# A change to a kernel

A Trainium2 kernel in raw Bass. Each change is traced through the code before it is run; then its result is given, and at the end why.

## The inputs

From the reference program:

~~~python
D_MODEL = 1024
BATCH = 1
SEQ = 512
DEPTH = 1
ATT_HEADS = 8
ATT_HD = 64
ATT_W = ATT_HEADS * ATT_HD
IDX_HEADS = 4
IDX_HD = 64
TOPK_MAX = 256
QBLOCK = 128
GLA_HEADS = 4
GLA_DK = 64
GLA_DV = 128
GLA_W = GLA_HEADS * GLA_DV
GLA_GATE_RANK = 16
GLA_TAU = 16.0
GLA_CHUNK = 64
ROPE_THETA = 500000.0
ROT_DIM = ATT_HD // 4
NORM_EPS = 1e-6
NEG = -1e30
PROJ_SIZES = (
    ATT_W, ATT_W, ATT_W,
    IDX_HEADS * IDX_HD,
    IDX_HD,
    IDX_HEADS,
    ATT_W,
    GLA_HEADS * GLA_DK,
    GLA_HEADS * GLA_DK,
    GLA_W,
    GLA_GATE_RANK,
    GLA_W,
)
PROJ_TOTAL = sum(PROJ_SIZES)
kernel_name = "hymba_dsa_gla_sandwich_block"
_drawn_inputs = setup_inputs
def setup_inputs(seed: int = 0) -> dict:
    key = jax.random.key(seed)
    ks = jax.random.split(key, 9)
    x = jax.random.normal(ks[0], (BATCH, SEQ, D_MODEL), jnp.float32)
    positions = jnp.broadcast_to(jnp.arange(SEQ, dtype=jnp.int32)[None, :], (BATCH, SEQ))
    w_in = jax.random.normal(ks[1], (D_MODEL, PROJ_TOTAL), jnp.float32) * D_MODEL ** -0.5
    w_gla_gate_up = jax.random.normal(ks[2], (GLA_GATE_RANK, GLA_HEADS * GLA_DK), jnp.float32) * GLA_GATE_RANK ** -0.5
    b_gla_gate = 0.01 * jax.random.normal(ks[3], (GLA_HEADS * GLA_DK,), jnp.float32)
    gla_norm_w = 1.0 + 0.02 * jax.random.normal(ks[4], (GLA_DV,), jnp.float32)
    w_out = jax.random.normal(ks[5], (ATT_W + GLA_W, D_MODEL), jnp.float32) * (ATT_W + GLA_W) ** -0.5
    pre_norm_w = 1.0 + 0.02 * jax.random.normal(ks[6], (D_MODEL,), jnp.float32)
    post_norm_w = 1.0 + 0.02 * jax.random.normal(ks[7], (D_MODEL,), jnp.float32)
    return {"x": x, "positions": positions, "w_in": w_in, "w_gla_gate_up": w_gla_gate_up,
            "b_gla_gate": b_gla_gate, "gla_norm_w": gla_norm_w, "w_out": w_out,
            "pre_norm_w": pre_norm_w, "post_norm_w": post_norm_w}
def setup_inputs(seed=0):
    import zlib
    import numpy as np
    out = dict(_drawn_inputs(seed))
    spreads = {}
    factors = {'b_gla_gate': 8.0, 'gla_norm_w': 4.109, 'post_norm_w': 4.057}
    for name, (base, spread) in spreads.items():
        noise = np.random.default_rng([zlib.crc32(name.encode()), seed]).standard_normal(out[name].shape)
        drawn = base * np.exp(spread * noise) if base else spread * noise
        out[name] = __import__('jax').numpy.asarray(drawn.astype(out[name].dtype))
    for name, factor in factors.items():
        out[name] = (out[name] * factor).astype(out[name].dtype)
    return out
~~~

## The kernel

This version passes the check below. Parts that the changes do not touch are left out, as marked.

~~~python
from contextlib import ExitStack
import concourse.bass as bass
from concourse import mybir
P = 128
SEQ, D_MODEL = 512, 1024
TILES = SEQ // P
KT = D_MODEL // P
ATT_HEADS, ATT_HD = 8, 64
IDX_HEADS, IDX_HD = 4, 64
GLA_HEADS, GLA_DK, GLA_DV, GATE_RANK = 4, 64, 128, 16
ATT_W, GLA_W = ATT_HEADS * ATT_HD, GLA_HEADS * GLA_DV
HALF = ATT_HD // 4 // 2
# ... lines 13 to 17 left out
LEVELS = 7
# ... lines 19 to 28 left out
CHUNKS = [
# ... lines 30 to 38 left out
C_IDX, C_GQK, C_AQ, C_AK, C_AV, C_AGATE, C_GV, C_GGATE = range(8)
NC = len(CHUNKS)
# ... lines 41 to 43 left out
IDENT, CUM, REV, CAUSAL, FREQ, NCONST = 0, 128, 256, 384, 512, 520
GENERAL = [4, 5, 6]
GENERAL_LATE = [4, 5, 6, 0, 1]
OUT_BANKS = [2, 3]
# ... lines 48 to 50 left out
def units(tiles):
    return [(t, h) for t in tiles for h in range(ATT_HEADS)]
def schedule():
    groups = [(c, half, t) for c in range(NC) for half in range(2) for t in range(TILES)]
    fill = {g: [] for g in groups}
    def at(c, half, t, *steps):
        fill[(c, half, t)].extend(steps)
    for t in range(TILES):
        at(C_IDX + 1, 0, t // 2, ("idxT", t))
        at(C_IDX + 1, 1, t // 2, ("gz", t))
        at(C_GQK + 1, 0, t, ("rowT", C_GQK, t), ("cum", t))
        at(C_AQ + 1, 0, t, ("rowT", C_AQ, t))
        at(C_AK + 1, 0, t, ("rowT", C_AK, t))
        at(C_GV + 1, 0, t, ("kv", t))
# ... lines 65 to 71 stand in the diff
        at(*groups[first + n], step)
# ... lines 73 to 127 stand in the diff
    def take(key, bank):
        jobs[key] = (bank, used[bank])
        used[bank] += 1
    late = False
    for s in plan:
        if s[0] == "proj" and s[2] == 0:
            take(("proj", s[1], s[3]), s[3])
        elif s[0] in ("xT", "idxT", "score", "gz", "rowT", "cum", "pairs", "kv", "qk", "pT", "mixT"):
            if s[0] == "kv" and s[1] == TILES - 1:
                continue
            banks = GENERAL_LATE if late else GENERAL
            take(s, banks[ring % len(banks)])
            ring += 1
        elif s[0] == "glaout":
            banks = GENERAL_LATE if late else GENERAL
            for odd in range(2):
                take((*s, odd), banks[ring % len(banks)])
                ring += 1
# ... lines 146 to 156 stand in the diff
                 consts, level_masks, out):
    plan = schedule()
    jobs = psum_jobs(plan)
    UNITS = [s[1:] for s in plan if s[0] == "qk"]
    unit_no = {u: n for n, u in enumerate(UNITS)}
    PAIRS = [s[1:] for s in plan if s[0] == "pairs"]
    x_v = x.rearrange("b (t p) d -> (b t) p d", p=P)
    out_v = out.rearrange("b (t p) d -> (b t) p d", p=P)
    w_in_v = w_in.rearrange("(p k) n -> p k n", k=KT)
    w_out_v = w_out.rearrange("(p k) n -> p k n", k=KT)
    with ExitStack() as ctx:
        place = [(nc.sbuf_base + 63) // 32 * 32]
        def put(name, shape, dt=F32, offset=None):
# ... lines 170 to 172 left out
            at = place[0] if offset is None else offset
# ... lines 174 to 176 left out
        def sb(name, shape, dt=F32, offset=None):
            return put(name, shape, dt, offset)[0]
        def sem(name):
            return ctx.enter_context(nc.semaphore(name))
        cst = sb("cst", [P, NCONST])
        lvl = sb("lvl", [P, LEVELS, P], U8)
# ... lines 183 to 191 left out
        ssq = sb("ssq", [P, 4, TILES])
# ... lines 193 to 200 left out
        oss = sb("oss", [P, 5, TILES])
        pwr = sb("pwr", [P, 1])
        xm = sb("xm", [P, TILES, D_MODEL])
        hT_hi = sb("hT_hi", [P, KT, SEQ], F32R)
        hT_lo = sb("hT_lo", [P, KT, SEQ], F32R)
        w_hi = sb("w_hi", [P, 2, KT // 2, 512], F32R)
        w_lo = sb("w_lo", [P, 2, KT // 2, 512], F32R)
        raw = sb("raw", [P, 2, KT // 2, 512])
        aqT = sb("aqT", [P, 4, SEQ])
# ... lines 210 to 216 stand in the diff
        bT = sb("bT", [P, 2, SEQ], offset=idx_at + 8192)
        qi = sb("qi", [P, 2, SEQ], offset=idx_at + 12288)
        yout = sb("yout", [P, 2, D_MODEL], offset=idx_at)
        xre = sb("xre", [P, 2, D_MODEL], offset=idx_at + 8192)
        work, work_at = put("work", [P, 1152])
# ... lines 222 to 228 stand in the diff
        og = sb("og", [P, 2, 512], offset=lg_at)
        Pb, p_at = put("Pb", [P, 2, 512])
        lgt = sb("lgt", [P, TILES, 256], offset=p_at)
        pTb, pt_at = put("pTb", [P, 2, 512])
        rel = sb("rel", [P, 2, 512], offset=pt_at)
# ... lines 234 to 253 stand in the diff
        def raw_value(n):
            pieces = [len(CHUNKS[m // 2]) if m < 2 * NC else 1 for m in range(n % 2, n + 1, 2)]
            return 16 * sum(pieces)
        def wait_full(eng, key):
            b, n = jobs[key]
            eng.wait_ge(full[b], n + 1)
            return bank[b]
        def is_free(eng, key):
            b, n = jobs[key]
            if n > 0:
                eng.wait_ge(moved[b], n)
            return bank[b]
        def wait_moved(eng, key):
            b, n = jobs[key]
            eng.wait_ge(moved[b], n + 1)
        def half_done(eng, n):
            c, half = divmod(n, 2)
            if half == 0:
                eng.wait_ge(s["t_half"], c + 1)
            else:
                wait_full(eng, ("proj", c, TILES - 1))
# ... lines 275 to 280 left out
        def filled(key):
            return full[jobs[key][0]]
        def emptied(key):
            return moved[jobs[key][0]]
# ... lines 285 to 288 left out
        def _(sp):
            def load_weights(n):
                if n >= 2:
                    if n - 2 < 2 * NC:
                        sp.wait_ge(s["a_whi"], n - 1)
                        sp.wait_ge(s["v_wlo"], n - 1)
                    else:
                        sp.wait_ge(s["a_wo"], 2 * (n - 1 - 2 * NC))
                        sp.wait_ge(s["v_wo"], 2 * (n - 1 - 2 * NC))
                if n < 2 * NC:
                    c, half = divmod(n, 2)
                    col = 0
                    for first, width in CHUNKS[c]:
                        sp.dma_start(raw[:, n % 2, :, col:col + width],
                                     w_in_v[:, half * KT // 2:(half + 1) * KT // 2, first:first + width]
                                     ).then_inc(d_raw[n % 2], 16)
                        col += width
                else:
                    j = n - 2 * NC
                    sp.dma_start(raw[:, n % 2, :, :].rearrange("p k n -> p (k n)"),
# ... lines 309 to 320 stand in the diff
            sp.wait_ge(s["v_bias"], TILES - 1)
            sp.dma_start(postw[:, :], post_norm_w.partition_broadcast(P)).then_inc(d_post, 16)
            wait_moved(sp, ("glaout", TILES - 1, 1))
            for t in range(2):
                sp.dma_start(xre[:, t % 2, :], x_v[t]).then_inc(d_xre[t % 2], 16)
            for t in range(TILES):
                for n in range(2):
                    cols = slice(512 * n, 512 * (n + 1))
                    sp.wait_ge(s["v_y"], 2 * t + n + 1)
                    sp.dma_start(out_v[t][:, cols], yout[:, t % 2, cols]).then_inc(d_out[t % 2], 16)
                if t + 2 < TILES:
                    sp.dma_start(xre[:, t % 2, :], x_v[t + 2]).then_inc(d_xre[t % 2], 16)
            for n in range(2):
                sp.wait_ge(d_out[n], 16 * TILES)
        @block.tensor
        def _(pe):
            def xT(t, g):
# ... lines 338 to 344 stand in the diff
                    last = nc.tensor.transpose(b[:, P * j:P * (j + 1)], xm[:, t, k::KT], ident())
                last.then_inc(filled(("xT", t, g)), 1)
            def proj(c, half, t):
                n, w = 2 * c + half, WIDTH[c]
                b = bank[t]
                if t == 0:
# ... lines 351 to 357 stand in the diff
                    k = half * (KT // 2) + j
                    h_hi, h_lo = (a[:, k, P * t:P * (t + 1)] for a in (hT_hi, hT_lo))
                    v_hi, v_lo = (a[:, n % 2, j, 0:w] for a in (w_hi, w_lo))
                    nc.tensor.matmul(b[:, 0:w], h_hi, v_hi, start=(k == 0), stop=False)
                    nc.tensor.matmul(b[:, 0:w], h_hi, v_lo, start=False, stop=False)
                    last = nc.tensor.matmul(b[:, 0:w], h_lo, v_hi, start=False, stop=(k == KT - 1))
                if half == 1:
                    last.then_inc(full[t], 1)
                if half == 0 and t == TILES - 1:
                    last.then_inc(s["t_half"], 1)
            def idxT_(t):
                pe.wait_ge(s["g_rope"], t + 1)
                b = is_free(pe, ("idxT", t))
                for j in range(4):
                    last = nc.tensor.transpose(b[:, P * j:P * (j + 1)], idxrow[:, t, P * j:P * (j + 1)], ident())
                last.then_inc(filled(("idxT", t)), 1)
            def score(t, h):
# ... lines 375 to 378 left out
                lo = 64 * (h % 2)
                nc.tensor.matmul(b[:, 0:n], idxT[lo:lo + 64, h // 2, P * t:P * (t + 1)], idxT[lo:lo + 64, 2, 0:n],
                                 start=True, stop=True).then_inc(filled(("score", t, h)), 1)
            def gz(t):
                wait_moved(pe, ("idxT", t))
                if t == 0:
                    pe.wait_ge(d_small, 48)
                b = is_free(pe, ("gz", t))
                nc.tensor.matmul(b[:, 0:256], idxT[0:GATE_RANK, 3, P * t:P * (t + 1)], wup[:, :],
                                 start=True, stop=True).then_inc(filled(("gz", t)), 1)
            def rowT(c, t):
                src = row if c != C_GQK else grow
                if c == C_GQK:
                    wait_moved(pe, ("proj", c, t))
                else:
                    pe.wait_ge(s["g_rope"], TILES * (1 + (C_AQ, C_AK).index(c)) + t + 1)
                b = is_free(pe, ("rowT", c, t))
                for j in range(4):
                    last = nc.tensor.transpose(b[:, P * j:P * (j + 1)], src[:, t, P * j:P * (j + 1)], ident())
# ... lines 398 to 403 stand in the diff
                                     start=True, stop=True)
                nc.tensor.matmul(b[:, 256:512], cst[:, REV:REV + P], lg[:, t, :],
                                 start=True, stop=True).then_inc(filled(("cum", t)), 1)
            def pairs(lev, odd):
                key = ("pairs", lev, odd)
                pe.wait_ge(s["v_X"], 2 * (lev + 1))
                b = is_free(pe, key)
                for n in range(GLA_HEADS // 2 * TILES):
                    g, t = divmod(n, TILES)
                    x = X[64 * odd:64 * odd + 64, lev % 2, g, P * t:P * (t + 1)]
                    for part in range(1 if lev == 0 else 2):
                        a, c = (0, 64) if lev == 0 else (64 * part, 64 * part)
                        last = nc.tensor.matmul(b[64 * part:64 * part + 64, 64 * n:64 * (n + 1)],
                                                x[:, a:a + 64], x[:, c:c + 64], start=True, stop=True)
                last.then_inc(filled(key), 1)
            def kv(t):
# ... lines 420 to 422 left out
                wait_moved(pe, ("proj", C_GV, t))
                b = is_free(pe, ("kv", t))
                for h in range(GLA_HEADS):
                    lo = 64 * (h % 2)
                    last = nc.tensor.matmul(b[lo:lo + 64, P * (h // 2):P * (h // 2 + 1)],
# ... lines 428 to 430 left out
            def glaout(t):
# ... lines 432 to 437 left out
                for odd in range(2):
                    key = ("glaout", t, odd)
                    b = is_free(pe, key)
                    for h in range(odd, GLA_HEADS, 2):
                        lo, o = 64 * odd, b[:, P * (h // 2):P * (h // 2 + 1)]
                        last = nc.tensor.matmul(o, AT[:, h, t, :], gv[:, t, P * h:P * (h + 1)],
                                                start=True, stop=(t == 0))
                        if t > 0:
                            last = nc.tensor.matmul(o, qi[lo:lo + 64, h // 2, P * t:P * (t + 1)],
                                                    S[lo:lo + 64, t - 1, h // 2, :], start=False, stop=True)
                    last.then_inc(filled(key), 1)
            def qk_(t, h):
                n, lo = (t + 1) * P, 64 * (h % 2)
# ... lines 451 to 453 left out
                nc.tensor.matmul(b[:, 0:n], aqT[lo:lo + 64, h // 2, P * t:P * (t + 1)], akT[lo:lo + 64, h // 2, 0:n],
                                 start=True, stop=True).then_inc(filled(("qk", t, h)), 1)
            def pT(t, h):
# ... lines 457 to 459 left out
                for j in range(t + 1):
                    last = nc.tensor.transpose(b[:, P * j:P * (j + 1)], Pb[:, u % 2, P * j:P * (j + 1)], ident())
                last.then_inc(filled(("pT", t, h)), 1)
            def pv(t, h):
                u = unit_no[(t, h)]
                wait_moved(pe, ("pT", t, h))
                if h == 0:
                    wait_moved(pe, ("proj", C_AV, t))
                    is_free(pe, ("att", t))
                b = bank[O_BANK]
                for j in range(t + 1):
                    last = nc.tensor.matmul(b[:, 64 * h:64 * (h + 1)], pTb[:, u % 2, P * j:P * (j + 1)],
                                            av[:, j, 64 * h:64 * (h + 1)], start=(j == 0), stop=(j == t))
                if h == ATT_HEADS - 1:
                    last.then_inc(full[O_BANK], 1)
                else:
                    last.then_inc(s["t_pv"], 1)
            def mixT(t, g):
                pe.wait_ge(s["v_am"], t + 1)
                pe.wait_ge(s["v_gm"], GLA_HEADS * (t + 1))
                b = is_free(pe, ("mixT", t, g))
# ... lines 481 to 504 stand in the diff
            for step in plan:
                if step[0] in parts:
                    parts[step[0]](*step[1:])
        @block.scalar
        def _(act):
            act.dma_start(prew[:, :], pre_norm_w.rearrange("(p k) -> p k", k=KT)).then_inc(d_prew, 16)
            act.dma_start(pos[:, :], positions).then_inc(d_pos, 16)
            act.dma_start(wup[:, :], w_up).then_inc(d_small, 16)
            act.dma_start(bgate[:, :], b_gate.partition_broadcast(P)).then_inc(d_small, 16)
            act.dma_start(glaw[:, :], gla_norm_w.partition_broadcast(P)).then_inc(d_small, 16)
            def angles():
                act.wait_ge(s["v_ang"], 9)
# ... lines 517 to 521 left out
            def prep(n):
# ... lines 523 to 526 left out
                nc.scalar.activation(w_hi[:, n % 2, :, 0:w], raw[:, n % 2, :, 0:w], ACT.Copy).then_inc(s["a_whi"], 1)
            def xT(t, g):
                j = 2 * t + g
                wait_moved(act, ("xT", t, g))
                nc.scalar.activation(hT_hi[:, 4 * g:4 * g + 4, P * t:P * (t + 1)],
                                     row[:, j % 4, :].rearrange("p (k n) -> p k n", k=4),
                                     ACT.Copy).then_inc(s["a_hTh"], 1)
            def ssq_(t):
# ... lines 535 to 537 left out
                nc.scalar.activation(E[:, :, :].rearrange("p a b -> p (a b)"), xm[:, t, :], ACT.Square,
                                     accum_out=ssq[:, 0, t:t + 1]).then_inc(s["a_ssq"], 1)
            def evac(c, t):
# ... lines 541 to 581 left out
            def cum(t):
# ... lines 583 to 586 left out
                nc.scalar.activation(lg[:, t, :], b[:, 256:512], ACT.Exp, scale=1 / 16).then_inc(emptied(key), 1)
            def rowT(c, t):
                key = ("rowT", c, t)
                b = wait_full(act, key)[:, :].rearrange("p (k n) -> p k n", k=4)
                if c == C_GQK:
                    nc.scalar.activation(gqkT[:, 0:2, P * t:P * (t + 1)], b[:, 0:2, :], ACT.Copy, scale=GLA_DK ** -0.5)
                    nc.scalar.activation(gqkT[:, 2:4, P * t:P * (t + 1)], b[:, 2:4, :], ACT.Copy)\
                        .then_inc(emptied(key), 1)
                else:
                    dst = aqT if c == C_AQ else akT
                    nc.scalar.activation(dst[:, :, P * t:P * (t + 1)], b, ACT.Copy).then_inc(emptied(key), 1)
            def exp_level(lev):
                half = P // 2 >> lev
                e = E[:, :, :].rearrange("p g (n i) -> p (g n) i", i=2 * half)
                act.wait_ge(s["v_D"], lev + 1)
                nc.scalar.activation(e[:, :, 0:half], e[:, :, 0:half], ACT.Exp, scale=-1 / 16).then_inc(s["a_E"], 1)
# ... lines 603 to 608 stand in the diff
                exp_level(0)
            def level(lev):
                if lev + 1 < LEVELS:
                    exp_level(lev + 1)
            def pairs(lev, odd):
                if lev > 0:
                    return
                key = ("pairs", lev, odd)
                b = wait_full(act, key)
                act.wait_ge(s["g_init"], 4)
                nc.scalar.activation(AT[0:64, odd::2, :, 64:128],
                                     b[0:64, :].rearrange("p (g t n) -> p g t n", g=GLA_HEADS // 2, t=TILES),
                                     ACT.Copy).then_inc(emptied(key), 1)
            def qk_(t, h):
                u, n = unit_no[(t, h)], (t + 1) * P
                wait_moved(act, ("qk", t, h))
                nc.scalar.activation(Pb[:, u % 2, 0:n], Pb[:, u % 2, 0:n], ACT.Exp, bias=nmax[:, u:u + 1], scale=-1.0,
                                     accum_out=psums[:, u:u + 1]).then_inc(s["a_p"], 1)
            def pT(t, h):
# ... lines 628 to 633 left out
                nc.scalar.activation(pTb[:, u % 2, 0:n], b[:, 0:n], ACT.Copy).then_inc(emptied(key), 1)
            def glaout(t):
                wait_moved(act, ("glaout", t, 0))
                wait_moved(act, ("glaout", t, 1))
                for h in range(GLA_HEADS):
                    if GLA_HEADS * t + h > 0:
                        act.wait_ge(s["a_gsq"], GLA_HEADS * t + h)
                    nc.scalar.activation(E[:, 0, 0:P], og[:, t % 2, P * h:P * (h + 1)], ACT.Square,
                                         accum_out=gss[:, 0, GLA_HEADS * t + h:GLA_HEADS * t + h + 1])\
                        .then_inc(s["a_gsq"], 1)
# ... lines 644 to 650 stand in the diff
                nc.scalar.activation(w_hi[:, k // 4, k % 4:k % 4 + 2, :], src[:, :, 512:1024], ACT.Copy)\
# ... lines 652 to 668 stand in the diff
            for step in plan:
                if step[0] in parts:
                    parts[step[0]](*step[1:])
        @block.vector
        def _(dve):
            V = nc.vector
            def angles():
                a, turns, r, c = (ang[:, n, :, :] for n in range(4))
                magic = 1.5 * 2.0 ** 23
                steps = [
# ... lines 679 to 686 left out
                    lambda: V.tensor_scalar(r, r, PI_BELOW, -PI_BELOW, ALU.min, ALU.max),
                    lambda: V.scalar_tensor_tensor(c, r, -1.0, r, ALU.mult, ALU.min),
                    lambda: V.tensor_scalar(c, c, PI / 2, None, ALU.add),
                ]
                dve.wait_ge(d_pos, 16)
                dve.wait_ge(d_cst, 16)
                for n, step in enumerate(steps):
# ... lines 694 to 718 stand in the diff
                V.tensor_tensor(w_lo[:, n % 2, :, 0:w], raw[:, n % 2, :, 0:w], w_hi[:, n % 2, :, 0:w].bitcast(F32),
                                ALU.subtract).then_inc(s["v_wlo"], 1)
            def evac(c, t):
                if c not in (C_AGATE, C_GGATE):
                    return
                o = 0 if c == C_AGATE else ATT_W
                wait_moved(dve, ("proj", c, t))
                g = xm[:, t, o:o + 512]
                V.scalar_tensor_tensor(g, th[:, :], 1.0, g, ALU.add, ALU.mult).then_inc(s["v_gate"], 1)
            def cand(t):
                at = sum((u + 1) * P for u in range(1, t))
                return work[:, at:at + (t + 1) * P]
            def bias_of(t):
                if t == 0:
                    return cst[:, CAUSAL:CAUSAL + P]
                at = sum((u + 1) * P for u in range(1, t))
                return bias[:, at:at + (t + 1) * P]
            def score(t, h):
# ... lines 737 to 739 left out
                if h == 0:
                    V.tensor_scalar(dst, rel[:, i % 2, 0:n], wt, None, ALU.mult).then_inc(s["v_score"], 1)
                    return
                dve.wait_ge(s["v_score"], 5 * (t - 1) + h)
                V.scalar_tensor_tensor(dst, rel[:, i % 2, 0:n], wt, dst, ALU.mult, ALU.add).then_inc(s["v_score"], 1)
# ... lines 745 to 747 left out
                    V.tensor_tensor(dst, dst, cst[:, CAUSAL:CAUSAL + P], ALU.add).then_inc(s["v_score"], 1)
# ... lines 749 to 759 left out
                    V.tensor_scalar(bias_of(t), cand(t), TAKEN, NEG, ALU.is_gt, ALU.mult).then_inc(s["v_bias"], 1)
# ... lines 761 to 770 left out
            def qkdiag():
# ... lines 772 to 774 left out
                V.tensor_tensor(prod, grow[:, :, 0:256], grow[:, :, 256:512], ALU.mult).then_inc(s["v_qk"], 1)
# ... lines 776 to 779 left out
                V.tensor_scalar(qkd[:, 1, :], qkd[:, 0, :], GLA_DK ** -0.5, None, ALU.mult).then_inc(s["v_qk"], 1)
# ... lines 781 to 792 left out
            def qinter():
                wait_moved(dve, ("rowT", C_GQK, TILES - 1))
                dve.wait_ge(s["a_dec"], 2)
                V.tensor_tensor(qi[:, :, :], gqkT[:, 0:2, :], E[:, :, :], ALU.mult).then_inc(s["v_qi"], 1)
                diff(0)
            def level(lev):
# ... lines 799 to 805 left out
                V.tensor_tensor(x[:, :, 0:half], k[:, :, 0:half], e[:, :, 0:half], ALU.mult).then_inc(s["v_X"], 1)
                V.tensor_tensor(x[:, :, half:], q[:, :, half:], e[:, :, half:], ALU.mult).then_inc(s["v_X"], 1)
                if lev + 1 < LEVELS:
                    diff(lev + 1)
            def pairs(lev, odd):
# ... lines 811 to 816 left out
                for part in range(2):
                    at = slice(64 * part, 64 * part + 64)
                    last = V.copy_predicated(
# ... lines 820 to 823 left out
            def kv(t):
# ... lines 825 to 834 left out
                for g in range(2):
                    last = V.scalar_tensor_tensor(S[:, t, g, :], S[:, t - 1, g, :], dec[:, g, t:t + 1],
                                                  b[:, P * g:P * (g + 1)], ALU.mult, ALU.add)
                last.then_inc(emptied(key), 1)
            def glaout(t):
# ... lines 840 to 842 left out
                for odd in range(2):
                    key = ("glaout", t, odd)
                    b = wait_full(dve, key)
                    for h in range(odd, GLA_HEADS, 2):
                        n = GLA_HEADS * t + h
                        last = V.scalar_tensor_tensor(og[:, t % 2, P * h:P * (h + 1)], gv[:, t, P * h:P * (h + 1)],
# ... lines 849 to 851 left out
            def glafin(t):
# ... lines 853 to 868 left out
            def pT(t, h):
# ... lines 870 to 875 left out
                V.tensor_copy(pTb[:, u % 2, 0:n], b[:, 0:n]).then_inc(emptied(key), 1)
            def attfin(t):
                key = ("att", t)
                dve.wait_ge(s["a_p"], ATT_HEADS * (t + 1))
# ... lines 880 to 882 left out
                dve.wait_ge(s["v_gate"], t + 1)
                V.tensor_tensor(xm[:, t, 0:ATT_W], b[:, :], xm[:, t, 0:ATT_W], ALU.mult).then_inc(emptied(key), 1)
# ... lines 885 to 887 left out
                V.tensor_tensor(heads, heads, rinv[:, ATT_HEADS * t:ATT_HEADS * (t + 1)].unsqueeze(2)
                                .broadcast_to([P, ATT_HEADS, ATT_HD]), ALU.mult).then_inc(s["v_am"], 1)
            def wprep(j):
# ... lines 891 to 893 left out
                V.tensor_tensor(hT_lo[:, k:k + 2, :], src[:, :, 0:512], hT_hi[:, k:k + 2, :].bitcast(F32),
                                ALU.subtract).then_inc(s["v_wo"], 1)
                dve.wait_ge(s["a_wo"], 2 * j + 2)
                V.tensor_tensor(w_lo[:, k // 4, k % 4:k % 4 + 2, :], src[:, :, 512:1024],
                                w_hi[:, k // 4, k % 4:k % 4 + 2, :].bitcast(F32), ALU.subtract)\
                    .then_inc(s["v_wo"], 1)
            def mixT(t, g):
# ... lines 901 to 949 stand in the diff
                pool.wait_ge(s["g_rstd"], 1)
                G.tensor_tensor(ssq[:, 2, :], ssq[:, 1, :], pwr[:, :].broadcast_to([P, TILES]), ALU.pow)\
                    .then_inc(s["g_rstd"], 1)
                pool.wait_ge(s["g_rstd"], 2)
                G.tensor_scalar(ssq[:, 3, :], ssq[:, 2, :], 0.5, None, ALU.mult).then_inc(s["g_rstd"], 1)
            def rope(a, t):
                heads = a.shape[1]
# ... lines 957 to 964 left out
                G.tensor_tensor(by_cos, x4, cosd[:, t, :, :].rearrange("p a b -> p (a b)").unsqueeze(1)
                                .broadcast_to([P, heads, 2 * HALF]), ALU.mult).then_inc(s["g_ropet"], 1)
# ... lines 967 to 972 left out
            def evac(c, t):
                if c == C_IDX:
# ... lines 975 to 979 left out
                    G.tensor_copy(idxrow[:, t, 320:384], idxrow[:, t, 256:320]).then_inc(s["g_rope"], 1)
                elif c in (C_AQ, C_AK):
                    wait_moved(pool, ("proj", c, t))
                    rope(row[:, t, :].rearrange("p (h n) -> p h n", h=ATT_HEADS), t).then_inc(s["g_rope"], 1)
                elif c == C_GGATE:
                    pool.wait_ge(s["v_gate"], TILES + t + 1)
                    if t == 0:
                        pool.wait_ge(d_small, 48)
# ... lines 988 to 990 left out
            def level(lev):
                if lev > 0:
                    return
                pool.wait_ge(s["v_qk"], 3)
                for t in range(TILES - 1):
                    wait_moved(pool, ("rowT", C_GQK, t))
                    wait_moved(pool, ("cum", t))
                    k = grow[:, t, 256:512]
                    G.tensor_tensor(k, k, lg[:, t, :], ALU.mult).then_inc(s["g_kt"], 1)
            def glaout(t):
                n = GLA_HEADS * t
                pool.wait_ge(s["a_gsq"], n + GLA_HEADS)
                G.tensor_scalar(gss[:, 1, n:n + 4], gss[:, 0, n:n + 4], 1 / GLA_DV, EPS, ALU.mult, ALU.add)\
                    .then_inc(s["g_grs"], 1)
# ... lines 1005 to 1018 stand in the diff
def kernel(**inputs):
    import numpy as np
    import concourse.bacc as bacc
    from concourse.bass_utils import run_bass_kernel_spmd as run
    nc = bacc.Bacc("TRN2", target_bir_lowering=False, num_devices=1)
    i = np.arange(P)
    consts = np.zeros((P, NCONST), np.float32)
# ... lines 1026 to 1032 left out
    masks = np.stack([(far >> (LEVELS - 1 - lev) == 1) & (i[None, :] > i[:, None]) for lev in range(LEVELS)], 1)
# ... lines 1034 to 1040 left out
    for name, a in arrays.items():
        aps.append(nc.dram_tensor(name, a.shape, mybir.dt.from_np(a.dtype), kind="ExternalInput").ap())
# ... lines 1043 to 1045 left out
~~~

## The check

Each version is built for the chip and then run in the instruction-level simulator with its race detector on. The run must end, and the outputs must be finite and agree with the reference within bounds. A version can fail by a data race, a semaphore race, a deadlock, NaN or inf, wrong values, a read of memory that it has not written, or a refusal by the build. The simulator fills memory that was never written with NaN and refuses most reads of bytes that still belong to an earlier tile. The race detector takes semaphore waits and drains, with what follows from them, as order. Queue order serves between TensorE's matmuls and transposes, except in the row-tile case below; on another engine it does not order a compute instruction's write after an earlier compute instruction's read, whatever the distance. It also counts as data races, when nothing orders them, two engines on one PSUM bank and 32-partition quadrant, reads included; two matmuls from different row tiles of one tiling mode into one bank and quadrant; and two Pool instructions in which different Q7 cores both read or both write the same 16 partitions, the cores being counted from each operand's start partition. A wait on an engine's compute instruction covers its earlier compute instructions. Most reads of SBUF or PSUM bytes last written under another tensor's name are refused, padding included.

## Change 1, to the kernel above

~~~diff
--- before.py
+++ after.py
@@ -65,7 +65,8 @@
     for t in range(1, TILES):
         at(*groups[groups.index((C_IDX + 1, 0, 1)) + t], *[("score", t, h) for h in range(IDX_HEADS)])
     at(C_IDX + 1, 1, 2, ("logalpha",))
-    at(C_GQK + 1, 1, 0, ("qkdiag",), ("qinter",))
+    at(C_GQK + 1, 0, 0, ("qkdiag",))
+    at(C_GQK + 1, 0, 3, ("qinter",), ("level", 0))
     first = groups.index((C_IDX + 1, 1, 1))
     rounds = [("topk", t, r) for t in range(1, TILES) for r in range(ROUNDS)]
     for n, step in enumerate(rounds):
@@ -73,55 +74,52 @@
     first, last = groups.index((C_GQK + 1, 1, 1)), groups.index((C_GV, 0, 3))
     for n in range(2 * LEVELS):
         lev, odd = divmod(n, 2)
-        g = groups[first + n * (last - first) // (2 * LEVELS - 1)]
-        if odd == 0:
-            at(*g, ("level", lev))
-        at(*g, ("pairs", lev, odd))
+        g = first + n * (last - first) // (2 * LEVELS - 1)
+        if odd == 0 and lev > 0:
+            at(*groups[g - 2], ("level", lev))
+        at(*groups[g], ("pairs", lev, odd))
     first = groups.index((C_AV + 1, 0, 0))
     for n, u in enumerate(units(range(TILES - 1))):
         at(*groups[first + n], ("unit", *u))
     for t in range(2):
         at(NC - 1, 1, t + 1, ("glaout", t))
         at(NC - 1, 1, t + 2, ("glafin", t))
-    plan = [("xT", 0, 0), ("xT", 0, 1), ("prep", 0), ("xT", 1, 0), ("xT", 1, 1)]
+    at(NC - 1, 1, 0, ("wprep", 0))
+    at(NC - 1, 1, 2, ("wprep", 1))
+    plan = [("xT", 0, 0), ("xT", 0, 1), ("prep", 0), ("xT", 1, 0), ("ssq", 0), ("xT", 1, 1)]
     for c, half, t in groups:
         plan.append(("proj", c, half, t))
         n = 2 * c + half
         if n == 0:
-            plan += [[("prep", 1), ("xT", 2, 0), ("xT", 2, 1)], [("xT", 3, 0), ("xT", 3, 1)],
-                     [("angles",)], [("ssq", u) for u in range(TILES)]][t]
+            plan += [[("xT", 2, 0), ("prep", 1), ("ssq", 1), ("xT", 2, 1)], [("xT", 3, 0), ("ssq", 2), ("xT", 3, 1)],
+                     [("angles",), ("ssq", 3)], [("masks",)]][t]
         elif t == 0 and n < 2 * NC - 1:
             plan.append(("prep", n + 1))
         if half == 1:
             plan.append(("evac", c, t))
         plan += fill[(c, half, t)]
-    post = units([TILES - 1])
-    between = [[("wprep", 0)], [("wprep", 1)], [("glaout", 2), ("wprep", 2)], [("wprep", 3), ("glafin", 2)],
-               [("mixT", 0, 0), ("mixT", 0, 1), ("glaout", 3)], [("glafin", 3)], [("mixT", 1, 0), ("mixT", 1, 1)], []]
-    for u, steps in zip(post, between):
+    between = [[("glaout", 2), ("wprep", 2)], [("wprep", 3), ("glafin", 2)], [("glaout", 3), ("mixT", 0, 0), ("mixT", 0, 1)],
+               [("glafin", 3), ("mixT", 1, 0), ("mixT", 1, 1)], [("mixT", 2, 0), ("mixT", 2, 1)], [("outp", 0, 0)],
+               [("outp", 0, 1), ("fin", 0)], [("outp", 1, 0)]]
+    for u, steps in zip(units([TILES - 1]), between):
         plan.append(("unit", *u))
         plan += steps
-    plan += [("outp", 0), ("mixT", 2, 0), ("mixT", 2, 1), ("fin", 0), ("outp", 1), ("mixT", 3, 0), ("mixT", 3, 1),
-             ("fin", 1), ("outp", 2), ("fin", 2), ("outp", 3), ("fin", 3)]
-    out, made = [], []
-    def behind(k):
-        if 0 <= k - 1 < len(made):
-            out.append(("pT", *made[k - 1]))
-        if 0 <= k - 2 < len(made):
-            out.append(("pv", *made[k - 2]))
-            if made[k - 2][1] == ATT_HEADS - 1:
-                out.append(("attfin", made[k - 2][0]))
-    left = 2
+    plan += [("behind",), ("outp", 1, 1), ("fin", 1), ("behind",), ("outp", 2, 0), ("mixT", 3, 0), ("mixT", 3, 1),
+             ("outp", 2, 1), ("fin", 2), ("outp", 3, 0), ("outp", 3, 1), ("fin", 3)]
+    out, all_units, n = [], units(range(TILES)), 0
     for step in plan:
+        if step[0] not in ("unit", "behind"):
+            out.append(step)
+            continue
         if step[0] == "unit":
-            made.append(step[1:])
             out.append(("qk", *step[1:]))
-            behind(len(made) - 1)
-        else:
-            out.append(step)
-            if len(made) == TILES * ATT_HEADS and left:
-                behind(len(made) + 2 - left)
-                left -= 1
+        if 0 < n <= len(all_units):
+            out.append(("pT", *all_units[n - 1]))
+        if n > 1:
+            out.append(("pv", *all_units[n - 2]))
+            if all_units[n - 2][1] == ATT_HEADS - 1:
+                out.append(("attfin", all_units[n - 2][0]))
+        n += 1
     return out
 def psum_jobs(plan):
     jobs, used, ring = {}, [0] * 8, 0
@@ -146,11 +144,8 @@
         elif s[0] == "pv" and s[2] == 0:
             take(("att", s[1]), O_BANK)
         elif s[0] == "outp":
-            for n, b in enumerate(OUT_BANKS):
-                take(("outp", s[1], n), b)
-        if s[0] == "wprep":
-            if not late:
-                ring = 0
+            take(s, OUT_BANKS[s[2]])
+        if s == ("proj", NC - 1, 1, TILES - 1):
             late = True
     return jobs
 def layer_kernel(nc, x, positions, w_in, w_up, b_gate, gla_norm_w, w_out, pre_norm_w, post_norm_w,
@@ -210,7 +205,6 @@
         akT = sb("akT", [P, 4, SEQ])
         av = sb("av", [P, TILES, ATT_W])
         row, row_at = put("row", [P, TILES, 512])
-        mT_hi = sb("mT_hi", [P, 2, KT, P], F32R, offset=row_at)
         idxrow, idx_at = put("idxrow", [P, TILES, 512])
         idxT = sb("idxT", [P, 4, SEQ])
         gqkT = sb("gqkT", [P, 4, SEQ], offset=idx_at)
@@ -222,7 +216,6 @@
         postw = sb("postw", [P, D_MODEL], offset=work_at)
         bias = sb("bias", [P, 1280])
         grow, grow_at = put("grow", [P, TILES, 512])
-        mT_lo = sb("mT_lo", [P, 2, KT, P], F32R, offset=grow_at)
         gv, gv_at = put("gv", [P, TILES, GLA_W])
         X = sb("X", [P, 2, 2, SEQ], offset=gv_at)
         lg, lg_at = put("lg", [P, TILES, 256])
@@ -234,20 +227,24 @@
         E = sb("E", [P, 2, SEQ])
         AT, at_at = put("AT", [P, GLA_HEADS, TILES, P])
         lvl_in = sb("lvl_in", [P, LEVELS, P], I32, offset=at_at)
+        mT_hi, mT_lo = ([sb(f"mT_{part}{t}", [P, KT, P], F32R, offset=at + 4 * P * KT * n)
+                         for t, (at, n) in enumerate(places)] for part, places in (
+            ("hi", [(row_at, 0), (row_at, 1), (at_at, 0), (gv_at, 0)]),
+            ("lo", [(grow_at, 0), (grow_at, 1), (at_at, 1), (gv_at, 1)])))
         S = sb("S", [P, TILES - 1, 2, GLA_DV])
         th = sb("th", [P, 512])
         assert place[0] <= nc.sbuf_usable_end, place[0] - nc.sbuf_usable_end
         bank = [ctx.enter_context(nc.psum_tensor(f"bank{n}", [P, 512], F32)) for n in range(8)]
         full = [sem(f"bank{n}_full") for n in range(8)]
         moved = [sem(f"bank{n}_moved") for n in range(8)]
-        d_cst, d_prew, d_small, d_mask, d_pos, d_post = (sem(n) for n in (
-            "d_cst", "d_prew", "d_small", "d_mask", "d_pos", "d_post"))
+        d_ident, d_cst, d_prew, d_small, d_mask, d_pos, d_post = (sem(n) for n in (
+            "d_ident", "d_cst", "d_prew", "d_small", "d_mask", "d_pos", "d_post"))
         d_x = [sem(f"d_x{t}") for t in range(TILES)]
         d_raw = [sem(f"d_raw{n}") for n in range(2)]
         d_xre = [sem(f"d_xre{n}") for n in range(2)]
         d_out = [sem(f"d_out{n}") for n in range(2)]
         names = ("a_ssq a_hTh a_whi a_ang a_th a_la a_dec a_E a_p a_gsq a_mTh a_osq a_wo "
-                 "v_hTl v_wlo v_ang v_score v_cand v_best v_bias v_lg v_gate v_qk v_qi v_D v_X "
+                 "g_hTl v_wlo v_ang v_score v_cand v_best v_bias v_lg v_gate v_qk v_qi v_D v_X "
                  "v_gm v_rinv v_am v_mean v_y v_wo "
                  "g_init g_rstd g_ropet g_rope g_iw g_kt g_gate g_grs g_ors t_half t_pv").split()
         s = {n: sem(n) for n in names}
@@ -309,12 +306,12 @@
                                  w_out_v[:, 2 * j:2 * j + 2, :].rearrange("p k n -> p (k n)")
                                  ).then_inc(d_raw[n % 2], 16)
             sp.dma_start(xm[:, 0, :], x_v[0]).then_inc(d_x[0], 16)
-            sp.dma_start(cst[:, :], consts).then_inc(d_cst, 16)
+            sp.dma_start(cst[:, 0:P], consts[:, 0:P]).then_inc(d_ident, 16)
             load_weights(0)
-            sp.dma_start(xm[:, 1, :], x_v[1]).then_inc(d_x[1], 16)
+            for t in range(1, TILES):
+                sp.dma_start(xm[:, t, :], x_v[t]).then_inc(d_x[t], 16)
             load_weights(1)
-            for t in range(2, TILES):
-                sp.dma_start(xm[:, t, :], x_v[t]).then_inc(d_x[t], 16)
+            sp.dma_start(cst[:, P:], consts[:, P:]).then_inc(d_cst, 16)
             sp.dma_start(lvl_in[:, :, :], level_masks).then_inc(d_mask, 16)
             for n in range(2, 2 * NC + WOUT_PIECES):
                 load_weights(n)
@@ -338,7 +335,7 @@
                 if g == 0:
                     pe.wait_ge(d_x[t], 16)
                     if t == 0:
-                        pe.wait_ge(d_cst, 16)
+                        pe.wait_ge(d_ident, 16)
                 b = is_free(pe, ("xT", t, g))
                 for j in range(4):
                     k = 4 * g + j
@@ -351,7 +348,7 @@
                     pe.wait_ge(s["a_whi"], n + 1)
                     pe.wait_ge(s["v_wlo"], n + 1)
                 if n == 0:
-                    pe.wait_ge(s["v_hTl"], 2 * (t + 1))
+                    pe.wait_ge(s["g_hTl"], 2 * (t + 1))
                 if half == 0:
                     is_free(pe, ("proj", c, t))
                 for j in range(KT // 2):
@@ -398,6 +395,7 @@
                 last.then_inc(filled(("rowT", c, t)), 1)
             def cum(t):
                 pe.wait_ge(s["v_lg"], 1)
+                pe.wait_ge(d_cst, 16)
                 b = is_free(pe, ("cum", t))
                 for g in range(2):
                     nc.tensor.matmul(b[:, P * g:P * (g + 1)], lg[:, t, P * g:P * (g + 1)], cst[:, CUM:CUM + P],
@@ -481,24 +479,25 @@
                 for j in range(4):
                     last = nc.tensor.transpose(b[:, P * j:P * (j + 1)], xm[:, t, 4 * g + j::KT], ident())
                 last.then_inc(filled(("mixT", t, g)), 1)
-            def outp(t):
-                if t == 0:
+            def outp(t, n):
+                key = ("outp", t, n)
+                if t == 0 and n == 0:
                     pe.wait_ge(s["a_wo"], 2 * WOUT_PIECES)
                     pe.wait_ge(s["v_wo"], 2 * WOUT_PIECES)
-                wait_moved(pe, ("mixT", t, 0))
-                wait_moved(pe, ("mixT", t, 1))
-                for n in range(2):
-                    b = is_free(pe, ("outp", t, n))
-                    for k in range(KT):
-                        m_hi, m_lo = (a[:, t % 2, k, :] for a in (mT_hi, mT_lo))
-                        if n == 0:
-                            v_hi, v_lo = hT_hi[:, k, :], hT_lo[:, k, :]
-                        else:
-                            v_hi, v_lo = (a[:, k // 4, k % 4, :] for a in (w_hi, w_lo))
-                        nc.tensor.matmul(b[:, :], m_hi, v_hi, start=(k == 0), stop=False)
-                        nc.tensor.matmul(b[:, :], m_hi, v_lo, start=False, stop=False)
-                        last = nc.tensor.matmul(b[:, :], m_lo, v_hi, start=False, stop=(k == KT - 1))
-                    last.then_inc(full[OUT_BANKS[n]], 1)
+                if n == 0:
+                    wait_moved(pe, ("mixT", t, 0))
+                    wait_moved(pe, ("mixT", t, 1))
+                b = is_free(pe, key)
+                for k in range(KT):
+                    m_hi, m_lo = mT_hi[t][:, k, :], mT_lo[t][:, k, :]
+                    if n == 0:
+                        v_hi, v_lo = hT_hi[:, k, :], hT_lo[:, k, :]
+                    else:
+                        v_hi, v_lo = (a[:, k // 4, k % 4, :] for a in (w_hi, w_lo))
+                    nc.tensor.matmul(b[:, :], m_hi, v_hi, start=(k == 0), stop=False)
+                    nc.tensor.matmul(b[:, :], m_hi, v_lo, start=False, stop=False)
+                    last = nc.tensor.matmul(b[:, :], m_lo, v_hi, start=False, stop=(k == KT - 1))
+                last.then_inc(filled(key), 1)
             parts = {"xT": xT, "proj": proj, "idxT": idxT_, "score": score, "gz": gz, "rowT": rowT, "cum": cum,
                      "pairs": pairs, "kv": kv, "glaout": glaout, "qk": qk_, "pT": pT, "pv": pv, "mixT": mixT,
                      "outp": outp}
@@ -603,6 +602,7 @@
                 nc.scalar.activation(e[:, :, half:], e[:, :, half:], ACT.Exp, scale=1 / 16).then_inc(s["a_E"], 1)
             def qinter():
                 act.wait_ge(s["v_qk"], 3)
+                wait_moved(act, ("cum", TILES - 1))
                 nc.scalar.activation(E[:, :, :], bT[:, :, :], ACT.Exp, scale=1 / 16).then_inc(s["a_dec"], 1)
                 act.wait_ge(s["a_dec"], 1)
                 nc.scalar.activation(dec[:, :, :], E[:, :, P - 1::P], ACT.Copy).then_inc(s["a_dec"], 1)
@@ -644,7 +644,9 @@
             def wprep(j):
                 act.wait_ge(d_raw[j % 2], raw_value(2 * NC + j))
                 if j == 0:
-                    wait_full(act, ("proj", NC - 1, TILES - 1))
+                    half_done(act, 2 * NC - 2)
+                if 2 * j == KT // 2:
+                    half_done(act, 2 * NC - 1)
                 src = raw[:, j % 2, :, :].rearrange("p (k m) n -> p k (m n)", k=2)
                 k = 2 * j
                 nc.scalar.activation(hT_hi[:, k:k + 2, :], src[:, :, 0:512], ACT.Copy).then_inc(s["a_wo"], 1)
@@ -652,17 +654,14 @@
                     .then_inc(s["a_wo"], 1)
             def mixT(t, g):
                 b = wait_full(act, ("mixT", t, g))
-                if t >= 2:
-                    wait_full(act, ("outp", t - 2, 1))
-                nc.scalar.activation(mT_hi[:, t % 2, 4 * g:4 * g + 4, :], b[:, :].rearrange("p (k n) -> p k n", k=4),
+                nc.scalar.activation(mT_hi[t][:, 4 * g:4 * g + 4, :], b[:, :].rearrange("p (k n) -> p k n", k=4),
                                      ACT.Copy).then_inc(s["a_mTh"], 1)
-            def outp(t):
-                for n in range(2):
-                    b = wait_full(act, ("outp", t, n))
-                    if 2 * t + n > 0:
-                        act.wait_ge(s["a_osq"], 2 * t + n)
-                    nc.scalar.activation(E[:, n, :], b[:, :], ACT.Square, accum_out=oss[:, n, t:t + 1])\
-                        .then_inc(s["a_osq"], 1)
+            def outp(t, n):
+                b = wait_full(act, ("outp", t, n))
+                if 2 * t + n > 0:
+                    act.wait_ge(s["a_osq"], 2 * t + n)
+                nc.scalar.activation(E[:, n, :], b[:, :], ACT.Square, accum_out=oss[:, n, t:t + 1])\
+                    .then_inc(s["a_osq"], 1)
             parts = {"prep": prep, "xT": xT, "ssq": ssq_, "angles": angles, "evac": evac, "idxT": idxT_, "score": score,
                      "logalpha": logalpha, "cum": cum, "rowT": rowT, "qinter": qinter, "level": level, "pairs": pairs, "qk": qk_,
                      "pT": pT, "glaout": glaout, "wprep": wprep, "mixT": mixT, "outp": outp}
@@ -694,25 +693,17 @@
                     if n > 0:
                         dve.wait_ge(s["v_ang"], n)
                     step().then_inc(s["v_ang"], 1)
-            def low_h(j):
-                t, g = divmod(j, 2)
-                dve.wait_ge(s["a_hTh"], j + 1)
-                at = (slice(None), slice(4 * g, 4 * g + 4), slice(P * t, P * (t + 1)))
-                V.tensor_tensor(hT_lo[at], row[:, j % 4, :].rearrange("p (k n) -> p k n", k=4),
-                                hT_hi[at].bitcast(F32), ALU.subtract).then_inc(s["v_hTl"], 1)
             def xT(t, g):
                 key, j = ("xT", t, g), 2 * t + g
                 b = wait_full(dve, key)
                 if j == 0:
                     dve.wait_ge(d_prew, 16)
+                if j >= 4:
+                    dve.wait_ge(s["g_hTl"], j - 3)
                 V.tensor_tensor(row[:, j % 4, :].rearrange("p (k n) -> p k n", k=4),
                                 b[:, :].rearrange("p (k n) -> p k n", k=4),
                                 prew[:, 4 * g:4 * g + 4].unsqueeze(2).broadcast_to([P, 4, P]),
                                 ALU.mult).then_inc(emptied(key), 1)
-                if j > 0:
-                    low_h(j - 1)
-                if j == 2 * TILES - 1:
-                    low_h(j)
             def prep(n):
                 w = WIDTH[n // 2]
                 dve.wait_ge(s["a_whi"], n + 1)
@@ -901,49 +892,65 @@
                 key = ("mixT", t, g)
                 dve.wait_ge(s["a_mTh"], 2 * t + g + 1)
                 b = bank[jobs[key][0]]
-                V.tensor_tensor(mT_lo[:, t % 2, 4 * g:4 * g + 4, :], b[:, :].rearrange("p (k n) -> p k n", k=4),
-                                mT_hi[:, t % 2, 4 * g:4 * g + 4, :].bitcast(F32), ALU.subtract)\
+                V.tensor_tensor(mT_lo[t][:, 4 * g:4 * g + 4, :], b[:, :].rearrange("p (k n) -> p k n", k=4),
+                                mT_hi[t][:, 4 * g:4 * g + 4, :].bitcast(F32), ALU.subtract)\
                     .then_inc(emptied(key), 1)
+            def weighted(t, n):
+                key = ("outp", t, n)
+                b = wait_full(dve, key)
+                dve.wait_ge(s["a_osq"], 2 * t + n + 1)
+                cols = slice(512 * n, 512 * (n + 1))
+                V.tensor_tensor(yout[:, t % 2, cols], b[:, :], postw[:, cols], ALU.mult).then_inc(emptied(key), 1)
+            def outp(t, n):
+                if n > 0:
+                    return
+                if t == 0:
+                    dve.wait_ge(d_post, 16)
+                if t >= 2:
+                    dve.wait_ge(d_out[t % 2], 32 * (t // 2))
+                weighted(t, 0)
             def fin(t):
                 c = slice(t, t + 1)
                 dve.wait_ge(s["a_osq"], 2 * (t + 1))
                 dve.wait_ge(s["g_ors"], 2 * t + 1)
                 V.scalar_tensor_tensor(oss[:, 3, c], oss[:, 1, c], 1 / D_MODEL, oss[:, 2, c], ALU.mult, ALU.add)\
                     .then_inc(s["v_mean"], 1)
+                weighted(t, 1)
                 dve.wait_ge(s["g_ors"], 2 * t + 2)
-                if t == 0:
-                    dve.wait_ge(d_post, 16)
-                if t >= 2:
-                    dve.wait_ge(d_out[t % 2], 32 * (t // 2))
                 dve.wait_ge(d_xre[t % 2], 16 * (t // 2 + 1))
                 for n in range(2):
-                    cols = slice(512 * n, 512 * (n + 1))
-                    y = yout[:, t % 2, cols]
-                    V.scalar_tensor_tensor(y, bank[OUT_BANKS[n]][:, :], oss[:, 4, c], postw[:, cols],
-                                           ALU.mult, ALU.mult).then_inc(emptied(("outp", t, n)), 1)
                     wait_moved(dve, ("outp", t, n))
-                    V.tensor_tensor(y, y, xre[:, t % 2, cols], ALU.add).then_inc(s["v_y"], 1)
+                    y = yout[:, t % 2, 512 * n:512 * (n + 1)]
+                    V.scalar_tensor_tensor(y, y, oss[:, 4, c], xre[:, t % 2, 512 * n:512 * (n + 1)],
+                                           ALU.mult, ALU.add).then_inc(s["v_y"], 1)
             parts = {"prep": prep, "xT": xT, "angles": angles, "evac": evac, "score": score, "topk": topk, "gz": gz,
                      "logalpha": logalpha, "qkdiag": qkdiag, "qinter": qinter, "level": level, "pairs": pairs,
                      "kv": kv, "glaout": glaout, "glafin": glafin, "qk": qk_, "pT": pT, "attfin": attfin,
-                     "wprep": wprep, "mixT": mixT, "fin": fin}
+                     "wprep": wprep, "mixT": mixT, "outp": outp, "fin": fin}
             for step in plan:
                 if step[0] in parts:
                     parts[step[0]](*step[1:])
         @block.gpsimd
         def _(pool):
             G = nc.gpsimd
+            G.memset(pwr[:, :], -0.5).then_inc(s["g_init"], 1)
             G.memset(idxrow[:, :, IW0 + IDX_HEADS:], 0.0).then_inc(s["g_init"], 1)
-            G.memset(pwr[:, :], -0.5).then_inc(s["g_init"], 1)
-            pool.wait_ge(d_mask, 16)
-            G.tensor_copy(lvl[:, :, :], lvl_in[:, :, :]).then_inc(s["g_init"], 1)
-            pool.wait_ge(s["g_init"], 3)
-            G.memset(AT[:, :, :, :], 0.0).then_inc(s["g_init"], 1)
-            pool.wait_ge(s["g_init"], 4)
             roped = [0]
+            def masks():
+                pool.wait_ge(d_mask, 16)
+                G.tensor_copy(lvl[:, :, :], lvl_in[:, :, :]).then_inc(s["g_init"], 1)
+                pool.wait_ge(s["g_init"], 3)
+                G.memset(AT[:, :, :, :], 0.0).then_inc(s["g_init"], 1)
+            def xT(t, g):
+                j = 2 * t + g
+                pool.wait_ge(s["a_hTh"], j + 1)
+                at = (slice(None), slice(4 * g, 4 * g + 4), slice(P * t, P * (t + 1)))
+                G.tensor_tensor(hT_lo[at], row[:, j % 4, :].rearrange("p (k n) -> p k n", k=4),
+                                hT_hi[at].bitcast(F32), ALU.subtract).then_inc(s["g_hTl"], 1)
             def ssq_(t):
                 if t < TILES - 1:
                     return
+                pool.wait_ge(s["g_init"], 2)
                 pool.wait_ge(s["a_ssq"], TILES)
                 G.tensor_scalar(ssq[:, 1, :], ssq[:, 0, :], 1 / D_MODEL, EPS, ALU.mult, ALU.add)\
                     .then_inc(s["g_rstd"], 1)
@@ -1005,14 +1012,19 @@
                 pool.wait_ge(s["g_grs"], 2 * t + 1)
                 G.tensor_tensor(gss[:, 2, n:n + 4], gss[:, 1, n:n + 4], pwr[:, :].broadcast_to([P, 4]), ALU.pow)\
                     .then_inc(s["g_grs"], 1)
-            def outp(t):
+            def outp(t, n):
+                if n > 0:
+                    return
                 pool.wait_ge(s["a_osq"], 2 * t + 1)
                 c = slice(t, t + 1)
                 G.tensor_scalar(oss[:, 2, c], oss[:, 0, c], 1 / D_MODEL, EPS, ALU.mult, ALU.add)\
                     .then_inc(s["g_ors"], 1)
+            def fin(t):
+                c = slice(t, t + 1)
                 pool.wait_ge(s["v_mean"], t + 1)
                 G.tensor_tensor(oss[:, 4, c], oss[:, 3, c], pwr[:, :], ALU.pow).then_inc(s["g_ors"], 1)
-            parts = {"ssq": ssq_, "evac": evac, "level": level, "glaout": glaout, "outp": outp}
+            parts = {"masks": masks, "xT": xT, "ssq": ssq_, "evac": evac, "level": level, "glaout": glaout,
+                     "outp": outp, "fin": fin}
             for step in plan:
                 if step[0] in parts:
                     parts[step[0]](*step[1:])
~~~

### Trace

1. Hunks in diff order.
 - schedule: `qkdiag` moves to (2,0,0), `qinter` and `level 0` to (2,0,3); other levels go two groups ahead of their pairs; `wprep` 0 and 1 move into the last projection; `outp` splits per half; the unit loop is rewritten.
 - psum_jobs: `outp` takes one bank per step; `late` flips at `("proj", NC - 1, 1, TILES - 1)`.
 - Buffers: four mT_hi and four mT_lo tiles over row, grow, AT and gv.
 - Semaphores: `d_ident` is added, `v_hTl` becomes `g_hTl`.
 - SP: constants split in two DMAs, x tiles earlier.
 - PE: `d_ident`, `g_hTl`, a `d_cst` wait in `cum`, `outp(t, n)`.
 - ACT: a `cum` wait in `qinter`, `half_done` in `wprep`, one wait gone from `mixT`.
 - DVE: `low_h` removed, a row-slot wait added, `weighted` and a new `fin`.
 - Pool: `masks`, `xT`, a `g_init` wait, `outp`/`fin` split.

2. Unit loop. Plan units are n=0..31, in the order of `all_units`. n=0 emits qk0; n=1 emits qk1, pT0; n=25 emits qk25, pT24, pv23 and attfin 2. The first "behind" is n=32: pT31, pv30. The second is n=33: pv31, attfin 3, and pT is barred by `n <= len(all_units)`. Each unit gets each step once. mixT(3) follows the second "behind", so its `v_am` wait for 4 has its producer earlier.

3. Level positions. first=21, last=51. Pairs groups are 21,23,25,27,30,32,34,37,39,41,44,46,48,51. Levels 1..6 go to 23,28,32,37,42,46. X has two slots: level 2 (28) reuses the slot of pairs 0 (21,23); level 3 (32) follows pairs(1,1) at 27; level 6 (46) follows pairs(4,1) at 41. No level is placed ahead of the pairs whose slot it overwrites. The waits at the head of DVE `level` are left out. Level 0's `diff(1)` and ACT's `exp_level(1)` share a step, so no cycle appears.

4. Does moved `qinter` read bT before `cum` lands? At (2,0,3) the fill order is rowT 3, cum 3, qinter, level 0, because the t loop appends first. `wait_moved(act, ("cum", TILES - 1))` precedes ACT's read of bT, and DVE gets past `a_dec` 2 only after it. Pool's grow multiply waits `v_qk` 3, rowT moved and cum moved, so both earlier readers of grow have finished. The waits of `qkdiag` are left out; the GQK evacuations it needs are at (1,1,t), ahead of (2,0,0).

5. Row slots in xT. DVE writes slot j%4; ACT reads it, then Pool after `pool.wait_ge(s["a_hTh"], j + 1)`. For j=4 DVE waits `g_hTl` 1, Pool's finish with slot 0, which itself follows ACT's read. For j=7 it waits 4, slot 3. PE's projection waits `g_hTl` 2, 4, 6, 8 for t=0..3. xT(3,1) stands at group t=1, before projection t=3. Row's next use follows a projection, so it is ordered behind the eighth increment. Pool's operands are SBUF only and start at partition 0, so each core keeps its own partitions. The output is F32R from Pool instead of DVE; the Trainium skill does not say that Pool lacks that type.

6. Pool start. `g_init` now counts pwr 1, idxrow 2, lvl 3, AT 4. `pow` in ssq waits 2. idxT on PE waits `g_rope`, a later Pool instruction, which covers the idxrow memset. The AT memset over lvl_in waits 3. ACT's AT write waits 4. `masks` waits `d_mask`, whose DMA SP issues without any wait, so Pool cannot lock there. The DVE waits for lvl are left out; counts 3 and 4 keep their meaning.

7. Constants. PE's transposes use columns 0:128, covered by `d_ident`. CUM and REV are read only in `cum`, which gains `pe.wait_ge(d_cst, 16)`. DVE waits `d_cst` in `angles`, ahead of CAUSAL uses in score.

8. ssq earlier. ssq(0) follows xT(1,0) and ssq(3) follows xT(3,1). Even if the omitted lines hold no DMA wait, ACT has already passed `wait_moved(act, ("xT", t, g))` for the tile, which rests on `d_x[t]`.

9. Does early `wprep` overwrite live weights? j=0 writes hT_hi k=0,1 and w_hi[:,0,0:2]; j=1 writes k=2,3 and w_hi[:,0,2:4]. `half_done(act, 14)` is c=7, half 0, so `t_half` 8: the last matmul of half 0, tile 3. Half 1 reads k=4..7 and slot 1 only, disjoint. j=2 has 2*j == 4 and waits full of proj(7,3), then writes k=4,5. DVE's w_lo write waits `a_wo` 2j+2; its hT_lo head is left out, though that line reads the hT_hi just made. Piece 16 in raw needs `a_whi` and `v_wlo` 15, piece 17 needs 16, both from preps earlier in the plan; piece 18 needs `a_wo` and `v_wo` 2. No cycle.

10. Banks. Until the last projection the ring uses 4,5,6. Banks 0 and 1 join after it, and `is_free` waits for the evacuations of proj(7,0) and proj(7,1). outp uses banks 2 and 3 alone thereafter. ACT's Square reads a bank first; DVE's `weighted` waits `a_osq` 2t+n+1 before its read, so the two never meet, and the moved increment covers both. PE's outp(1,0) waits moved from weighted(0,0), an earlier DVE step.

11. mT tiles. Each is 8*128*4 = 4096 bytes; row, grow, AT and gv are 8192 each, so two fit exactly. mT_hi[2] lies on AT, last read by PE glaout(3). mixT(2) is later in the plan, and ACT waits its full count; a wait covers PE's earlier instructions. mT_lo[2] waits `a_mTh`, behind that. mT_hi[3] lies on gv, which DVE glaout(3) also reads: ACT passed `wait_moved(act, ("glaout", t, 1))` for t=3 before mixT(3). mT_lo[3] on DVE waits the `a_mTh` of that ACT instruction, so DVE's own earlier read is ordered too. PE reads each tile after both mixT moves, under its own name.

12. E in outp(0,0). ACT's last earlier E write is glaout(3), with no direct wait. ACT's mixT(0) is later than glaout(3) in the plan; its `a_mTh` goes to DVE, then moved, then PE's outp wait, then ACT's full wait. The write is ordered.

13. Tail. weighted(0,0) writes yout over gqkT; the readers of gqkT finished before pairs, which PE consumed before outp. t=2 waits `d_out[0]` 32, the two stores of t=0. `g_ors`: outp(0,0) gives 1, fin 0 gives 2, outp(1,0) gives 3, up to 8, matching 2t+1 and 2t+2. DVE raises `v_mean` before waiting on Pool's second increment, so they do not block each other. The final multiply-add waits moved of both halves, which orders its read of yout; xre waits `d_xre`. SP reloads xre only after `v_y` 2t+2. The arithmetic is a reordering of the same product plus x.

14. Weighing. No cycle, lost order or overrun shows in the printed lines. The riskiest new access is mT[2] and mT[3] over AT and gv; `wait_full(act, ("mixT", t, g))` together with ACT's glaout waits closes it. Residual doubt lies in the omitted heads of `qkdiag`, `diff` and `level`, now run earlier, and in Pool writing F32R. The forecast is a pass.

Verdict before the run: it passes the check (chance of passing: 77 in 100).

### Result

The version passed the check.

## Why change 1 passed

A near version failed with a data race:

~~~text
PsumBankConflict: PSUM bank conflict (core 0): DVE READ(bank2) and the earlier Activation READ(bank2) both use PSUM bank 2, partitions 0-31, and nothing orders them: the earlier instruction is Activation instruction #222 and engine DVE is only synchronized with Activation instructions through #219.
Prior Instruction I-2661 : ACT Activation wait:S[bank2_full]>=9 out=[dt.float32@E_100_set:[[1024, 128], [1, 512]], dt.float32@oss_69_set:[[20, 128], [1, 1]]] in=[dt.float32@bank2_set:[[512, 128], [1, 512]], 0, 1, 0] func=ActivationFunctionType.Square  update:S[a_osq]++1
[cut]
~~~

From that version to this one:

~~~diff
--- before.py
+++ after.py
@@ -489,6 +489,4 @@
                     wait_moved(pe, ("mixT", t, 1))
                 b = is_free(pe, key)
-                if t > 0:
-                    pe.wait_ge(s["a_osq"], 2 * (t - 1) + n + 1)
                 for k in range(KT):
                     m_hi, m_lo = mT_hi[t][:, k, :], mT_lo[t][:, k, :]
@@ -898,13 +896,18 @@
                                 mT_hi[t][:, 4 * g:4 * g + 4, :].bitcast(F32), ALU.subtract)\
                     .then_inc(emptied(key), 1)
-            def outp(t, n):
+            def weighted(t, n):
                 key = ("outp", t, n)
                 b = wait_full(dve, key)
-                if t == 0 and n == 0:
-                    dve.wait_ge(d_post, 16)
-                if t >= 2 and n == 0:
-                    dve.wait_ge(d_out[t % 2], 32 * (t // 2))
+                dve.wait_ge(s["a_osq"], 2 * t + n + 1)
                 cols = slice(512 * n, 512 * (n + 1))
                 V.tensor_tensor(yout[:, t % 2, cols], b[:, :], postw[:, cols], ALU.mult).then_inc(emptied(key), 1)
+            def outp(t, n):
+                if n > 0:
+                    return
+                if t == 0:
+                    dve.wait_ge(d_post, 16)
+                if t >= 2:
+                    dve.wait_ge(d_out[t % 2], 32 * (t // 2))
+                weighted(t, 0)
             def fin(t):
                 c = slice(t, t + 1)
@@ -913,4 +916,5 @@
                 V.scalar_tensor_tensor(oss[:, 3, c], oss[:, 1, c], 1 / D_MODEL, oss[:, 2, c], ALU.mult, ALU.add)\
                     .then_inc(s["v_mean"], 1)
+                weighted(t, 1)
                 dve.wait_ge(s["g_ors"], 2 * t + 2)
                 dve.wait_ge(d_xre[t % 2], 16 * (t // 2 + 1))
~~~

The easiest place to break was the output banks. Both Activation and DVE read each output bank. Activation reads it for the `ACT.Square`, and DVE multiplies it by `postw` before the norm factor is known. Both start from the same `full` count, so that count gives no order between the two reads.

The order comes from `dve.wait_ge(s["a_osq"], 2 * t + n + 1)` in `weighted`, one count per Square. DVE's `moved` increment then stands behind both reads. PE's `is_free` alone guards reuse, so the removed PE wait on `a_osq` was not needed.

The near version's DVE `outp` went from `wait_full` to the multiply without that wait. The message names a DVE read and Activation #222 reading bank 2, with DVE synchronized only through #219. The Square waits for `bank2_full` 9: eight projections of tile 2, then `("outp", 0, 0)`. The DVE read is likely the multiply of that half; its instruction is not printed.

The PSUM page of the Trainium skill states the same rule: two engines on one bank and quadrant collide, reads against reads included. The message applies it. The wait is shown to order the pair in the simulator; on the chip, not run.

The trace in hindsight. The forecast was right. Step 10 decided it: Square first, `weighted` waiting `a_osq` 2t+n+1, and `moved` covering both reads. The level groups, the `g_hTl` counts, the tile sizes and the `g_ors` counts come out the same when recounted.

Steps 3, 4, 6 and 9 rested partly on left-out heads, and step 5 left open whether Pool may write F32R. The pass settles both for this check: the build took the Pool write, and no race was reported at the earlier `qkdiag` and `level`.

The last step called the mT tiles over AT and gv the riskiest access. The near run shows the two-reader bank was at least as exposed.

To carry over. When a change lets a second engine read a PSUM bank before the first reader is known to be done, look for a wait on that reader's own semaphore: a shared full count does not order two readers, and read against read is a conflict.
